# A change to a kernel

A Trainium2 kernel in raw Bass. Each change is traced through the code before it is run; then its result is given, and at the end why.

## The inputs

From the reference program:

~~~python
D_MODEL = 1024
BATCH = 1
SEQ = 256
DEPTH = 2
HEAD_DIM = 64
DIL_PAIRS = ((128, 1), (512, 4), (2048, 16))
N_DIL_GROUPS = len(DIL_PAIRS)
DIL_HEADS_PER_GROUP = 4
DIL_HEADS = N_DIL_GROUPS * DIL_HEADS_PER_GROUP
SB_HEADS = 4
DIL_WIDTH = DIL_HEADS * HEAD_DIM
SB_WIDTH = SB_HEADS * HEAD_DIM
DIL_OUT_WIDTH = DIL_HEADS_PER_GROUP * HEAD_DIM
N_BRANCHES = 2
IN_COLS = 3 * DIL_WIDTH + 3 * SB_WIDTH + N_BRANCHES * D_MODEL
D_FF = 2816
CONV_WIDTH = 3
ROPE_THETA = 500000.0
ROPE_DIM = HEAD_DIM // 4
Q_BLOCK = 128
NORM_EPS = 1e-5
MAX_POS_OFFSET = 4096
MASK_VALUE = -1e30
DEPTH_2 = 1
D_MIX = D_MODEL
GDN_WIDTH = D_MIX // 2
GDN_HEAD_DIM = 128
GDN_HEADS = GDN_WIDTH // GDN_HEAD_DIM
GDN_CHUNK = 64
LRU_WIDTH = D_MIX - GDN_WIDTH
LRU_BLOCKS = 8
LRU_BLOCK_DIM = LRU_WIDTH // LRU_BLOCKS
LRU_C = 8.0
CONV_WIDTH_2 = 4
D_FF_2 = 4 * D_MODEL
EPS = 1e-6
SPLIT_SIZES = (3 * GDN_WIDTH, GDN_WIDTH, GDN_HEADS, GDN_HEADS, LRU_WIDTH, LRU_WIDTH)
IN_COLS_2 = sum(SPLIT_SIZES)
def setup_inputs(seed=0):
    out = dict(first_inputs(seed))
    for name, value in second_inputs(seed + 1).items():
        if name != "x":
            out[name + "_2"] = value
    return out
def setup_inputs(seed=0):
    import zlib
    import numpy as np
    out = dict(_drawn_inputs(seed))
    spreads = {}
    factors = {'conv_b': 3.338,
     'norm_mix_w_2': 3.584,
     'gdn_norm_w_2': 18.183,
     'lru_conv_b_2': 10.263,
     'lru_gate_a_b_2': 200.0,
     'lru_gate_x_b_2': 64.0,
     'norm_mlp_w_2': 11.406,
     'final_norm_w_2': 21.888}
    for name, (base, spread) in spreads.items():
        noise = np.random.default_rng([zlib.crc32(name.encode()), seed]).standard_normal(out[name].shape)
        drawn = base * np.exp(spread * noise) if base else spread * noise
        out[name] = __import__('jax').numpy.asarray(drawn.astype(out[name].dtype))
    for name, factor in factors.items():
        out[name] = (out[name] * factor).astype(out[name].dtype)
    return out
~~~

## The kernel

This version passes the check below. Parts that the changes do not touch are left out, as marked.

~~~python
from contextlib import ExitStack
import numpy as np
import concourse.bass as bass
from concourse import mybir
F32 = mybir.dt.float32
F32R = mybir.dt.float32r
I32 = mybir.dt.int32
ACT = mybir.ActivationFunctionType
ALU = mybir.AluOpType
P = 128
T = 256
NB = T // P
D = 1024
KD = D // P
# ... lines 15 to 32 left out
LRU_C = 8.0
GELU_C = float(np.sqrt(2.0 / np.pi))
HALF = P // 2
LEVELS = 7
FF2_TILES = 4 * D // P
HID = 12
TICK0 = 8
SCRATCH = 14976
POOL_SLABS = {(2, "in"): (3, 4), (2, "out", "lru"): (3,), (2, "out", "gdn"): (0,), (2, "up", 0): (2,)}
for _l in range(DEPTH):
# ... lines 43 to 48 stand in the diff
ROUND = 1.5 * 2 ** 23
def short(x, bits):
    m, e = np.frexp(x)
    return float(np.ldexp(np.round(m * 2 ** bits), int(e) - bits))
_A = short(2 * np.pi, 10)
_B = short(2 * np.pi - _A, 10)
TWO_PI = (_A, _B, float(2 * np.pi - _A - _B))
PI_BELOW = float(np.nextafter(np.float32(np.pi), np.float32(0)))
SLOTS = 3
RAWS = 2
IDLE_TURNS = 16
SLAB = 2048
RING = 3
# ... lines 62 to 67 left out
def constants():
# ... lines 69 to 79 left out
    for base in (0, HEAD):
        for i in range(ROPE // 2):
            inv[base + i], inv[base + ROPE // 2 + i] = -freq[i], freq[i]
# ... lines 83 to 142 left out
def lru_blocks(a):
    out = np.zeros((P, 2, LT, P), np.float32)
    for n, name in enumerate(("lru_gate_a_w_2", "lru_gate_x_w_2")):
# ... lines 146 to 149 left out
class Slab:
    def __init__(self, n, stage, src, chunks, cols, index):
        self.n, self.stage, self.src, self.chunks, self.cols, self.index = n, stage, src, chunks, cols, index
        self.tiles = []
        self.freed = None
class Plan:
    def __init__(self, w):
        self.slabs = []
        self.stages = {}
        self.readers = []
        self.kinds = []
        self.counts = {}
        self.firsts = 0
        for l in range(DEPTH):
            win = w["w_in"][l]
            order = [("s", 3 * DIL_W), ("s", 3 * DIL_W + SB_W), ("v", 3 * DIL_W + 2 * SB_W)]
            order += [("rope", 256 * i) for i in range(6)]
            order += [("vd", 2 * DIL_W + 256 * i) for i in range(3)]
            order += [("gate", 3 * DIL_W + 3 * SB_W + 256 * i) for i in range(8)]
            for kind, c in order:
# ... lines 170 to 178 stand in the diff
                for j in range(n // 2):
                    c = (f0 + 2 * j) * P
                    self.add((l, "up", half), w["w_up"][l][:, c:c + 256], "fa")
                    self.add((l, "up", half), w["w_up"][l][:, FF + c:FF + c + 256], "fb")
                self.down((l, "down", half), w["w_down"][l], f0, n)
        win = w["w_in_2"][0]
        gw = 512
        order = [("ba", 4 * gw)] + [("conv", 256 * i) for i in (2, 3, 0, 1)]
        order += [("lconv", 4 * gw + 8 + 256 * i) for i in range(2)] + [("conv", 256 * i) for i in (4, 5)]
        order += [("lg", 5 * gw + 8 + 256 * i) for i in range(2)]
        order += [("z", 3 * gw + 256 * i) for i in range(2)]
        for kind, c in order:
            self.add((2, "in"), win[:, c:c + (8 if kind == "ba" else 256)], kind)
        for s in self.stages[(2, "in")]:
            s.conv = {1: 4, 2: 6, 3: 0, 4: 2, 5: 12, 6: 14, 7: 8, 8: 10}.get(s.index)
        for half, r in (("lru", GH * P), ("gdn", 0)):
            for c in range(4):
                self.add((2, "out", half), w["w_out_2"][0][r:r + LT * P, 256 * c:256 * c + 256], "xs")
        for half, (f0, n) in enumerate(PARTS2):
# ... lines 198 to 203 left out
        for s in self.slabs:
            if s.tiles:
                s.freed = ("main_tile", s.tiles[-1] + 1)
# ... lines 207 to 213 left out
    def add(self, stage, src, kind):
        rows, cols = src.shape
        index = len(self.stages.setdefault(stage, []))
        s = Slab(len(self.slabs), stage, src, rows // P, cols, index)
        s.kind = kind
        self.slabs.append(s)
        self.stages[stage].append(s)
        if kind:
            for _ in range(1 if kind == "ba" else 2):
                self.tile(s, kind)
# ... lines 224 to 233 left out
    READERS = {"s": ["s_tile"], "rope": ["q_swap", "q_cos"], "v": ["v_tile"], "vd": ["v_tile"], "gate": ["gate_raw"], "pa": ["ya_gated"],
               "pb": ["yb_gated"], "x": ["x_tile"], "xs": ["x_tile"], "fa": ["a_tile"], "fb": ["h_tile"], "conv": ["c_conv", "c_silu"],
# ... lines 236 to 239 left out
    def place(self):
        self.banks, self.at = [], []
        room = 0
        for t, kind in enumerate(self.kinds):
            if not room or kind in self.ALONE:
                self.banks.append([])
                room = 1 if kind in self.ALONE else 2
# ... lines 247 to 249 left out
    def tile(self, slab, kind):
        slab.tiles.append(len(self.readers))
        self.kinds.append(kind)
        pairs = []
        for name in self.READERS[kind]:
            self.counts[name] = self.counts.get(name, KD if name == "x_tile" else 0) + 1
            pairs.append((name, self.counts[name]))
        self.readers.append(pairs)
class Count:
    def __init__(self):
        self.covered, self.taken, self.sent = {}, {}, {}
    def due(self, name, value):
        fresh = value > self.covered.get(name, 0)
        if fresh:
            self.covered[name] = value
        return fresh
    def next(self, name, k=1):
        self.taken[name] = self.taken.get(name, 0) + k
        return self.taken[name]
    def one(self, name):
        self.sent[name] = self.sent.get(name, 0) + 1
        return 1
SEMS = [
    "load_consts", "load_rest", "load_params", "load_x0", "load_x1", "load_x2", "load_x3", "load_pos", "load_rows", "load_lru", "stored",
    "slab_in0", "slab_in1", "slab_in2",
    "split_hi", "split_lo", "pool_lo", "main_tile", "first_piece",
# ... lines 276 to 279 left out
    "hid_hi", "hid_lo",
    "gate_raw", "gate", "ya_gated", "yb_gated", "mixed",
# ... lines 282 to 291 left out
def build(nc, w, consts_d, params_d, lru_d, out):
    plan = Plan(w)
    with ExitStack() as ctx:
        S = {n: ctx.enter_context(nc.semaphore(n)) for n in SEMS}
# ... lines 296 to 313 left out
        psum = ctx.enter_context(nc.psum_tensor("psum", [P, 8, 512], F32))
        def C(name, a=0, b=None):
            at, n = CONST_COLS[name]
            return cst[:, at + a:at + (n if b is None else b)]
# ... lines 318 to 328 left out
        def tl(buf, i, n=T):
            return buf[:, i * n:(i + 1) * n]
        cut = Carve()
        x_in = scratch[:, 0:NB * D]
        qk = cut(12 * T)
        s_t = cut(4 * T)
        v_tok = cut(NB * 1024)
        gates = cut(16 * T)
        prob = cut(2 * 768)
        pT = cut(2 * 768)
# ... lines 339 to 345 stand in the diff
        cut = Carve()
        qkv = cut(12 * T)
        z_t, lru_x, lru_g = cut(4 * T), cut(4 * T), cut(4 * T)
        mats = cut(4096)
        attn = cut(1024)
        v_tk = cut(1024)
        norm_rows = cut(1024)
        state = cut(512)
        cbuf = cut(4 * (T + 3))
        AT, XT, MM = (tl(mats, i, 1024) for i in range(3))
# ... lines 356 to 364 left out
        def flat(bank, a, b):
            return psum_flat[:, bank * 512 + a:bank * 512 + b]
        psum_flat = psum[:, :, :].rearrange("p a b -> p (a b)")
        def part(buf, s):
            i = s.n % SLOTS
            return buf[:, i * SLAB:i * SLAB + s.chunks * s.cols]
        def main_bank(t):
            n, half = plan.at[t]
            return psum[:, n % RING, half * T:(half + 1) * T]
        def whole_bank(t):
            return psum[:, plan.at[t][0] % RING, :]
        def turned(m):
            return psum[:, BANK_SC + m % 4, 0:T]
        def paired(t):
            return plan.banks[plan.at[t][0]][-1] + 1
# ... lines 380 to 383 left out
        def hid_lo(i):
# ... lines 385 to 387 left out
        def hid_parts(first=0):
            return lambda i: (hid_hi(first + i), hid_lo(first + i))
        def by_chunk(buf, s):
            return part(buf, s).rearrange("p (k c) -> p k c", k=s.chunks)
        def heads(buf, n=P):
            return buf.rearrange("p (h c) -> p h c", c=n)
# ... lines 394 to 406 left out
        def prob_of(u):
            return tl(prob, u % 2, 512)
        def pT_of(u):
            return tl(pT, u % 2, 512)
        def loss_of(h):
            return tl(pT, h % 2, 512)[:, 0:384]
        def attn_of(h):
            return tl(prob, h % 2, 512)[:, 0:384]
# ... lines 415 to 426 left out
        def mat(buf, b, h):
            return buf[:, b * 512 + h * P:b * 512 + h * P + P]
# ... lines 429 to 437 left out
        def inner(buf, b, h):
            return buf[:, b * T + h * HALF:b * T + (h + 1) * HALF]
# ... lines 440 to 443 left out
        def _(eng):
            q = Count()
            eng.dma_start(cst[:, 0:EARLY], consts_d[:, 0:EARLY]).then_inc(S["load_consts"], 16)
            for s in plan.slabs:
# ... lines 448 to 466 left out
                if s.stage == (2, "up", 0) and s.index == 3:
                    if q.due("x_tile", KD + 24 * DEPTH + 2 * KD):
                        eng.wait_ge(S["x_tile"], KD + 24 * DEPTH + 2 * KD)
                    if q.due("hid_lo", LO_BEFORE_MLP):
                        eng.wait_ge(S["hid_lo"], LO_BEFORE_MLP)
                    eng.dma_start(gain_rows, w["final_norm_w_2"].unsqueeze(0).to_broadcast([P, D]))\
                        .then_inc(S["load_rows"], 16)
            for n, (b, half) in enumerate(Y_ORDER):
                if q.due("y_tile", n + 1):
                    eng.wait_ge(S["y_tile"], n + 1)
                eng.dma_start(out[0, b * P:(b + 1) * P, half * 512:(half + 1) * 512],
                              tl(y_out, n, 512)).then_inc(S["stored"], 16)
            eng.wait_ge(S["stored"], 16 * len(Y_ORDER))
        @block.tensor
        def _(pe):
# ... lines 482 to 490 stand in the diff
                                pe.wait_ge(S[name], value)
                name, value = s.low
                if q.due(name, value):
# ... lines 494 to 500 stand in the diff
                        middle()
                    ends = last and k == s.chunks - 1
                    if plan.kinds[t] in plan.WIDE:
                        i = act[2] + k0 + k
                        mul(whole_bank(t), hi[:, k, c], hid_pair(i), first and k == 0, False)
                        mm = mul(main_bank(t), lo[:, k, c], hid_hi(i), False, ends)
                        continue
                    ah, al = act[0](k0 + k)
                    if s.kind == "ba":
                        ps = main_bank(t)[0:s.cols, :]
                        trio = [(hi[:, k, :], ah), (hi[:, k, :], al), (lo[:, k, :], ah)]
                    elif s.kind in ("v", "vd"):
                        ps = main_bank(t)
                        if s.kind == "vd":
                            ah, al = by_parity(ah)[:, j, :], by_parity(al)[:, j, :]
                        else:
                            ah, al = ah[:, c], al[:, c]
                        trio = [(ah, hi[:, k, :]), (al, hi[:, k, :]), (ah, lo[:, k, :])]
                    else:
                        ps = main_bank(t)
# ... lines 521 to 527 stand in the diff
                for j, t in enumerate(s.tiles):
                    main_tile(s, t, j, act, base, middle=lambda: amid(2 * s.index + j))
                    between(2 * s.index + j)
            def down(stage, base, n):
                for s in plan.stages[stage]:
                    last = s.index % 2 == 1
                    tiles = s.tiles if last else plan.slabs[s.n + 1].tiles
                    for j, t in enumerate(tiles):
                        mm = main_tile(s, t, j, hid, base, 0 if not last else n // 2, not last, last)
                    if not last:
                        mm.then_inc(S["first_piece"], 1)
            def stat(two=False):
                kinds = 2 if two else 1
                pe.wait_ge(S["sq_added"], q.next("sq_added", (KD - 2) * kinds))
                for n in range(kinds):
                    mul(psum[:, BANK_T + n, 0:T], C("ones"), SUMS[n], True, False).then_inc(S["stat_sum"], 1)
                pe.wait_ge(S["square"], q.next("square", KD * kinds))
# ... lines 545 to 557 left out
            hid = (hid_parts(), "hid_lo", 0)
            xg_base = hid_base = 0
# ... lines 560 to 564 left out
            def raw_chunk(s, k, tiles):
# ... lines 566 to 569 left out
                for j in tiles:
                    t = s.tiles[j]
                    mm = mul(main_bank(t), by_chunk(raw, s)[:, k, j * P:j * P + P], tl(xg_full, k),
                             k == 0 and plan.at[t][1] == 0, k == KD - 1)
                    if k == KD - 1:
                        mm.then_inc(S["main_tile"], 1)
# ... lines 576 to 587 left out
            for l in range(DEPTH):
# ... lines 589 to 624 left out
                def dil_a(pu):
# ... lines 626 to 631 left out
                    for g, (at, keys) in enumerate(((0, T), (T, P), (T + P, P))):
                        for u in (2 * pu, 2 * pu + 1):
# ... lines 634 to 636 left out
                            k0 = 0 if g == 0 else qb * P
                            mm = mul(psum[:, BANK_SC + u % 2, at:at + keys], tl(qk, tile)[rows, qb * P:qb * P + P],
                                     tl(qk, 6 + tile)[rows, k0:k0 + keys])
# ... lines 640 to 652 left out
                def dil_c(pu):
# ... lines 654 to 657 left out
                    if q.due("hid_lo", hid_base + 2):
                        pe.wait_ge(S["hid_lo"], hid_base + 2)
                    h0, qb = units(2 * pu)
                    c = T * (h0 // 2) + qb * P
                    for i, (g, kb) in enumerate(dil_blocks(qb)):
# ... lines 663 to 668 left out
                for s in plan.stages[(l, "in")]:
# ... lines 670 to 688 left out
                            token_factor(2 * l + 1, True)
                    if s.raw:
                        for j in range(2):
                            if s.n:
                                for k in range(KD):
                                    raw_chunk(s, k, (j,))
                            between(2 * s.index + j)
                    else:
                        slab_two(s, xg, xg_base, between)
# ... lines 698 to 708 stand in the diff
                    for s in plan.stages[(l, "up", half)]:
                        slab_two(s, xg, xg_base, lambda i: stat() if i == half == 0 else None)
                    down((l, "down", half), hid_base, n)
                    hid_base += n
                xg_base += KD
            def wide(buf, i):
                return buf[:, i:i + 1].to_broadcast([buf.shape[0], P])
            def each_head(bank, lhsT, rhs):
                for h in range(GH):
                    mm = mul(psum[:, bank, h * P:h * P + P], lhsT(h), rhs(h))
                return mm
            def turn_heads(bank, src):
                for h in range(GH):
                    mm = nc.tensor.transpose(psum[:, bank, h * P:h * P + P], src(h), C("ident"))
# ... lines 723 to 738 left out
            def norm_sums(first, src, read):
# ... lines 740 to 742 left out
                for c in range(4):
                    if q.due("e_square", first + c + 1):
                        pe.wait_ge(S["e_square"], first + c + 1)
                    mul(psum[0:8, BANK_O, 0:T], C("pick", 7 - c, 15 - c), tl(src, c), c == 0, c == 3)\
                        .then_inc(S["d_sum"], 1)
            def spread(bank, rows):
                for n, c in enumerate(rows):
                    mm = mul(psum[:, bank, n * T:n * T + T], wide(C("ident")[0:8, :], c), N_RS)
# ... lines 751 to 770 left out
            def turn_blocks(bank, src):
                for h in range(GH):
                    for half, rows in enumerate(HALVES):
                        mm = mul(psum[rows, bank, h * HALF:(h + 1) * HALF], src(h, half), diagonal(C("ident"), half))
# ... lines 775 to 780 left out
            def level_ax(lv):
                for b in range(NB):
                    if q.due("e_x", 2 * (lv - 1) + b + 1):
                        pe.wait_ge(S["e_x"], 2 * (lv - 1) + b + 1)
                    for h in range(GH):
# ... lines 786 to 789 left out
                        for half, rows in enumerate(HALVES):
# ... lines 791 to 793 left out
            def level_x(lv):
                for b in range(NB):
# ... lines 796 to 799 left out
                    for h in range(GH):
# ... lines 801 to 804 left out
                        for half, rows in enumerate(HALVES):
# ... lines 806 to 848 left out
            last = 2 * (LEVELS - 1)
            def new_first():
                if q.due("e_xt", last - 1):
                    pe.wait_ge(S["e_xt"], last - 1)
# ... lines 853 to 861 left out
            def predicted():
                if q.due("e_state", 1):
                    pe.wait_ge(S["e_state"], 1)
                if q.due("e_xt", last):
                    pe.wait_ge(S["e_xt"], last)
# ... lines 867 to 887 left out
            for s in plan.stages[(2, "in")]:
# ... lines 889 to 942 left out
            for s in plan.stages[(2, "out", "lru")]:
                slab_two(s, (hid_parts(GH), "hid_lo", GH), hid_base, lambda i: spread_out() if i == 2 else None)
            hid_base += LT
            for s in plan.stages[(2, "out", "gdn")]:
                slab_two(s, hid, hid_base, lambda i: None)
            hid_base += GH
            for half, (f0, n) in enumerate(PARTS2):
                for s in plan.stages[(2, "up", half)]:
                    slab_two(s, xg, xg_base, lambda i: stat() if i == half == 0 else None)
                down((2, "down", half), hid_base, n)
                hid_base += n
            for n, (b, half) in enumerate(Y_ORDER):
                if q.due("x_tile", X_TOTAL - 4 * (1 - half)):
                    pe.wait_ge(S["x_tile"], X_TOTAL - 4 * (1 - half))
                if n == 2:
                    stat()
                for i in range(4):
                    mm = nc.tensor.transpose(psum[:, Y_BANKS[n], i * P:i * P + P],
                                             tl(xt, 4 * half + i)[:, b * P:b * P + P], C("ident"))
                mm.then_inc(S["y_turned"], 1)
            token_factor(7)
        @block.scalar
# ... lines 965 to 970 stand in the diff
                if n >= len(plan.slabs):
                    return
                s = plan.slabs[n]
                assert not s.raw
                if q.due(f"slab_in{n % SLOTS}", 16 * (n // SLOTS + 1)):
                    act.wait_ge(S[f"slab_in{n % SLOTS}"], 16 * (n // SLOTS + 1))
                if n >= SLOTS:
                    name, value = plan.slabs[n - SLOTS].freed
                    if q.due(name, value):
                        act.wait_ge(S[name], value)
                f(part(w_hi, s), part(raw, s), ACT.Copy).then_inc(S["split_hi"], 1)
# ... lines 982 to 986 left out
            def square_room(m, kinds=1, n=0):
                adds, sums = kinds * (KD - 2), 2 * kinds
                if m == 0:
# ... lines 990 to 993 left out
                    if n == kinds - 1:
                        q.next("sq_added", adds)
                        q.next("stat_sum", sums)
# ... lines 997 to 999 left out
            def prep(m, gain, square_gain=None):
                act.wait_ge(S["x_tile"], q.next("x_tile"))
# ... lines 1002 to 1006 left out
            def guess():
                act.preload_act_table_set(LOGEXP)
                act.wait_ge(S["var"], q.next("var"))
# ... lines 1010 to 1012 left out
            def hid_high(i, src):
                f(hid_hi(i), src, ACT.Copy).then_inc(S["hid_hi"], 1)
            act.preload_act_table_set(LOGEXP)
# ... lines 1016 to 1022 left out
            for m in range(KD):
                q.next("x_tile")
# ... lines 1025 to 1028 left out
            for l in range(DEPTH):
                guess()
                slabs = plan.stages[(l, "in")]
                for s in slabs:
# ... lines 1033 to 1057 left out
                    def take(s):
                        if s.kind in ("v", "vd"):
                            first = 0 if s.kind == "v" else NB
                            for j, t in enumerate(s.tiles):
                                if q.due("main_tile", paired(t)):
                                    act.wait_ge(S["main_tile"], paired(t))
# ... lines 1064 to 1066 left out
                                f(tl(v_tok, j, 1024)[:, v0:v0 + T], main_bank(t), ACT.Copy,
                                  scale=rtok[:, first + j:first + j + 1]).then_inc(S["v_tile"], 1)
                    if tick == 0:
                        act.preload_act_table_set(LOGEXP)
# ... lines 1071 to 1082 left out
                    if tick == 4:
                        if q.due("sb_out", 4 * (l + 1)):
                            act.wait_ge(S["sb_out"], 4 * (l + 1))
                        for i in range(2):
                            hid_high(8 + i, tl(psum[:, BANK_O, :], i))
                    if tick <= 0:
                        take(s)
                        split(s.n + SLOTS)
                        if l == 0 and s.index == 1:
                            if q.due("angle", 1):
                                act.wait_ge(S["angle"], 1)
                            f(SIN, SINR, ACT.Sin).then_inc(S["sine"], 1)
                            f(COS, SINR, ACT.Sin, scale=0.5).then_inc(S["sine"], 1)
# ... lines 1096 to 1116 stand in the diff
                for s in plan.stages[(l, "out")]:
                    for j in range(2):
                        prep(2 * s.index + j, lambda m: col(f"norm_ffn{l}", m))
                    split_behind(s, 4)
                guess()
                for half, (f0, n) in enumerate(PARTS1):
                    for s in plan.stages[(l, "up", half)]:
                        for j in range(2):
                            i = f0 + s.index // 2 * 2 + j
                            r = i % 4
                            if s.kind == "fa":
                                act.wait_ge(S["a_tile"], q.next("a_tile"))
# ... lines 1129 to 1133 left out
                            else:
                                act.wait_ge(S["h_tile"], q.next("h_tile"))
                                hid_high(i - f0, tl(h32, r))
                        if s.kind == "fa":
                            split(s.n + SLOTS)
                            for j in range(2):
                                r = (f0 + s.index // 2 * 2 + j) % 4
                                act.wait_ge(S["a_conv"], q.next("a_conv"))
# ... lines 1142 to 1146 left out
                    for s in plan.stages[(l, "down", half)]:
                        if s.index == 7 and half == len(PARTS1) - 1:
                            split(s.n - 1 + SLOTS)
                        if s.index % 2 == 1:
                            for j in range(2):
                                m = s.index // 2 * 2 + j
                                if half < len(PARTS1) - 1:
                                    act.wait_ge(S["x_tile"], q.next("x_tile"))
# ... lines 1155 to 1174 left out
            def row_guess():
                act.preload_act_table_set(LOGEXP)
                act.wait_ge(S["e_var"], q.next("e_var"))
# ... lines 1178 to 1219 left out
            def tap(s):
                act.wait_ge(S["c_tile"], q.next("c_tile", 2))
                for j, t in enumerate(s.tiles):
                    c = s.conv + j
                    lru = c >= 12
                    f(main_bank(t), tl(cbuf, c % 4, T + 3)[:, 3:],
                      ACT.Identity, scale=col("lru_conv", 3 * LT + c - 12) if lru else col("gdn_conv", 36 + c),
                      bias=col("lru_conv_b", c - 12) if lru else zero_col).then_inc(S["c_tap"], 1)
            def silu(s):
                if q.due("c_conv", 2 * s.index):
                    act.wait_ge(S["c_conv"], 2 * s.index)
                for j, t in enumerate(s.tiles):
                    f(tl(qkv, s.conv + j), main_bank(t), ACT.Silu).then_inc(S["c_silu"], 1)
            guess()
            for s in plan.stages[(2, "in")]:
# ... lines 1235 to 1239 left out
                if n == 1:
# ... lines 1241 to 1263 left out
                    act.wait_ge(S["var"], q.next("var"))
# ... lines 1265 to 1267 left out
                if n == 2:
                    tap(s)
                    silu(plan.stages[(2, "in")][1])
# ... lines 1271 to 1288 left out
                if n == 5:
                    act.preload_act_table_set(LOGEXP)
# ... lines 1291 to 1359 left out
                if n == 12:
# ... lines 1361 to 1363 left out
                    for t in range(LT):
                        if q.due("l_h", t + 1):
                            act.wait_ge(S["l_h"], t + 1)
                        hid_high(GH + t, tl(l_scan, t))
                    row_guess()
                    split(s.n + SLOTS)
            for s in plan.stages[(2, "out", "lru")]:
                if s.index == 0:
                    for i in range(4):
                        act.wait_ge(S["z_tile"], q.next("z_tile"))
                        f(tl(z_t, i), tl(z_t, i), ACT.Silu).then_inc(S["z_silu"], 1)
                split(s.n + SLOTS)
                if s.index == 1:
                    for h in range(GH):
                        if q.due("e_h", h + 1):
                            act.wait_ge(S["e_h"], h + 1)
                        hid_high(h, tl(z_t, h))
            q.next("x_tile", KD)
            for s in plan.stages[(2, "out", "gdn")]:
# ... lines 1383 to 1386 left out
            for half, (f0, n) in enumerate(PARTS2):
                for s in plan.stages[(2, "up", half)]:
                    for i in range(2 * s.index - 2, 2 * s.index + 2 * (s.index == n // 2 - 1)):
                        if i >= 0:
                            act.wait_ge(S["r_square"], q.next("r_square"))
                            hid_high(i, tl(h32, (f0 + i) % 4))
                    split(s.n + SLOTS)
                for s in plan.stages[(2, "down", half)]:
                    if s.index % 2 == 1:
                        for j in range(2):
                            m = s.index // 2 * 2 + j
                            act.wait_ge(S["x_tile"], q.next("x_tile"))
# ... lines 1399 to 1404 left out
        def _(dve):
# ... lines 1406 to 1409 left out
            def split(n):
                if n >= len(plan.slabs) or plan.slabs[n].low[0] != "split_lo":
                    return
                s = plan.slabs[n]
                if q.due("split_hi", n + 1 - RAWS):
                    dve.wait_ge(S["split_hi"], n + 1 - RAWS)
                v.tensor_tensor(part(w_lo, s), part(raw, s), part(w_hi, s).bitcast(F32), ALU.subtract)\
                    .then_inc(S["split_lo"], 1)
            def x_low(m, gain):
                dve.wait_ge(S["xg_hi"], q.next("xg_hi"))
                stt(tl(xg_lo, m), tl(xt, m), gain(m), tl(xg_hi, m).bitcast(F32), ALU.mult, ALU.subtract)\
                    .then_inc(S["xg_lo"], 1)
            def x_add(m, t):
                if q.due("main_tile", paired(t)):
                    dve.wait_ge(S["main_tile"], paired(t))
                if plan.kinds[t] == "xs":
                    v.tensor_tensor(tl(xt, m), tl(xt, m), main_bank(t), ALU.add).then_inc(S["x_tile"], 1)
                    return
                bank = whole_bank(t)
                v.tensor_tensor(tl(xt, m), tl(xt, m), bank[:, 0:T], ALU.add).then_inc(S["dve_step"], q.one("dve_step"))
                dve.wait_ge(S["dve_step"], q.sent["dve_step"])
                v.tensor_tensor(tl(xt, m), tl(xt, m), bank[:, T:2 * T], ALU.add).then_inc(S["x_tile"], 1)
            def x_stage(slabs, gain, ahead=2):
                for s in slabs:
                    for j, t in enumerate(s.tiles):
                        m = t - first_tile(slabs)
                        x_add(m, t)
                        if gain and j and s is slabs[-2] and len(slabs) == 4:
# ... lines 1438 to 1442 left out
                    elif s is slabs[-1]:
# ... lines 1444 to 1447 left out
                    elif s is not slabs[-2] and not (len(slabs) == 4 and s.index == 1):
                        split(s.n + SLOTS)
            def first_tile(slabs):
                return next(s.tiles[0] for s in slabs if s.tiles)
# ... lines 1452 to 1462 left out
            def norm(n, eps):
                variance(n, eps)
                dve.wait_ge(S["rs_guess"], q.next("rs_guess"))
# ... lines 1466 to 1472 left out
            def hid_low(i, src):
                dve.wait_ge(S["hid_hi"], q.next("hid_hi"))
                v.tensor_tensor(hid_lo(i), src, hid_hi(i).bitcast(F32), ALU.subtract).then_inc(S["hid_lo"], 1)
# ... lines 1476 to 1506 left out
            for m in range(KD):
                dve.wait_ge(S["xg_hi"], q.next("xg_hi"))
# ... lines 1509 to 1515 left out
            for l in range(DEPTH):
# ... lines 1517 to 1545 left out
                slabs = plan.stages[(l, "in")]
                for s in slabs:
                    tick = s.index - TICK0
                    def take(s):
                        for j, t in enumerate(s.tiles):
                            i = 2 * s.index + j
                            ps = main_bank(t)
                            if s.kind == "s":
                                if q.due("main_tile", paired(t)):
                                    dve.wait_ge(S["main_tile"], paired(t))
                                stt(tl(s_t, i), ps, HEAD ** -0.5 if i < 2 else 1.0, RSTD, ALU.mult, ALU.mult)\
                                    .then_inc(S["s_tile"], 1)
                            if s.kind == "rope":
                                r = 12 * l + i - 6
                                if q.due("main_tile", paired(t)):
                                    dve.wait_ge(S["main_tile"], paired(t))
# ... lines 1562 to 1565 left out
                            if s.kind == "gate":
                                if q.due("main_tile", paired(t)):
                                    dve.wait_ge(S["main_tile"], paired(t))
                                v.tensor_tensor(tl(gates, i - 24), ps, RSTD, ALU.mult).then_inc(S["gate_raw"], 1)
# ... lines 1570 to 1577 left out
                    if tick == 4:
                        if q.due("hid_hi", q.taken.get("hid_hi", 0) + 2):
                            dve.wait_ge(S["hid_hi"], q.taken.get("hid_hi", 0) + 2)
                        for i in range(2):
                            hid_low(8 + i, tl(psum[:, BANK_O, :], i))
# ... lines 1583 to 1597 left out
                    if s.index == 2:
                        if l == 0:
                            cosine()
                        v.tensor_tensor(COSR, COS, RSTD, ALU.mult).then_inc(S["dve_step"], q.one("dve_step"))
                        v.tensor_tensor(SINR, SIN, RSTD, ALU.mult).then_inc(S["dve_step"], q.one("dve_step"))
                        dve.wait_ge(S["dve_step"], q.sent["dve_step"])
                take(slabs[-1])
                if q.due("hid_hi", q.taken["hid_hi"] + 2):
                    dve.wait_ge(S["hid_hi"], q.taken["hid_hi"] + 2)
                for i in range(2):
# ... lines 1608 to 1628 stand in the diff
                x_stage(plan.stages[(l, "out")], lambda m: col(f"norm_ffn{l}", m))
                stats += 2
                norm(stats, EPS1)
                for r in range(4):
                    v.memset(tl(AB, r, T + 2)[:, 0:2], 0.0).then_inc(S["dve_step"], q.one("dve_step"))
                for half, (f0, n) in enumerate(PARTS1):
                    for s in plan.stages[(l, "up", half)]:
                        for j, t in enumerate(s.tiles):
                            r = (f0 + s.index // 2 * 2 + j) % 4
                            if q.due("main_tile", paired(t)):
                                dve.wait_ge(S["main_tile"], paired(t))
                            ps = main_bank(t)
                            if s.kind == "fa":
                                v.tensor_tensor(tl(AB, r, T + 2)[:, 2:], ps, RSTD, ALU.mult).then_inc(S["a_tile"], 1)
                            else:
                                dve.wait_ge(S["a_scaled"], q.next("a_scaled"))
                                v.tensor_tensor(tl(h32, r), ps, tl(s_scaled, r), ALU.mult).then_inc(S["h_tile"], 1)
                        for j in range(2):
                            i = f0 + s.index // 2 * 2 + j
                            r = i % 4
                            if s.kind == "fa":
                                dve.wait_ge(S["a_tap"], q.next("a_tap"))
# ... lines 1651 to 1659 left out
                            else:
                                hid_low(i - f0, tl(h32, r))
                        split(s.n + SLOTS)
                    last = half == len(PARTS1) - 1
                    gain = None
                    if last:
                        gain = (lambda m: col(f"norm_mix{l + 1}", m)) if l < DEPTH - 1 else (lambda m: gfg2[:, m:m + 1])
                    x_stage(plan.stages[(l, "down", half)], gain, 1 if last and l == DEPTH - 1 else 2)
# ... lines 1668 to 1677 left out
            split(plan.stages[(2, "in")][2].n)
            dve.wait_ge(S["var"], q.sent["var"])
            dve.wait_ge(S["rs_guess"], q.next("rs_guess"))
            newton(VAR, GUESS, TMP, RSTD, "rstd")
            dve.wait_ge(S["rstd"], q.sent["rstd"])
            t_ba = plan.stages[(2, "in")][0].tiles[0]
            if q.due("main_tile", paired(t_ba)):
                dve.wait_ge(S["main_tile"], paired(t_ba))
            v.tensor_tensor(N_VAR, main_bank(t_ba)[0:8, :], RSTD[0:8, :], ALU.mult).then_inc(S["b_rows"], 1)
            ba_v = ba.rearrange("p (b c) -> p b c", b=NB)
            def take(s, j):
                t = s.tiles[j]
                if q.due("main_tile", paired(t)):
                    dve.wait_ge(S["main_tile"], paired(t))
                ps = main_bank(t)
                if s.kind in ("conv", "lconv"):
                    v.tensor_tensor(tl(cbuf, (s.conv + j) % 4, T + 3)[:, 3:], ps, RSTD, ALU.mult).then_inc(S["c_tile"], 1)
                if s.kind == "z":
                    v.tensor_tensor(tl(z_t, 2 * (s.index - 11) + j), ps, RSTD, ALU.mult).then_inc(S["z_tile"], 1)
                if s.kind == "lg":
                    v.tensor_tensor(tl(lru_g, 2 * (s.index - 9) + j), ps, RSTD, ALU.mult)\
                        .then_inc(S["lg_tile"], q.one("lg_tile"))
            def convolve(s):
                dve.wait_ge(S["c_tap"], q.next("c_tap", 2))
                for j, t in enumerate(s.tiles):
                    c = s.conv + j
                    lru = c >= 12
                    dst = main_bank(t)
# ... lines 1706 to 1725 left out
            def row_rs():
                dve.wait_ge(S["e_guess"], q.next("e_guess"))
# ... lines 1728 to 1804 left out
            def level_mask(lv):
                for b in range(NB):
                    dve.wait_ge(S["d_ax"], q.next("d_ax"))
# ... lines 1808 to 1816 left out
            def level_add(lv):
                for b in range(NB):
                    dve.wait_ge(S["d_x"], q.next("d_x"))
# ... lines 1820 to 1855 left out
            def final_gain(first, count):
                for m in range(first, first + count):
# ... lines 1858 to 1886 left out
            slabs = plan.stages[(2, "in")]
            for s in slabs:
# ... lines 1889 to 1923 left out
                if n == 12:
                    unit_out()
                    dve.wait_ge(S["l_h"], q.sent["l_h"])
                    for t in range(LT):
                        hid_low(GH + t, tl(l_scan, t))
# ... lines 1929 to 1934 left out
                if n == 2:
                    dve.wait_ge(S["rs_guess"], q.next("rs_guess"))
# ... lines 1937 to 1952 left out
                if s.kind in ("conv", "lconv"):
# ... lines 1954 to 1958 left out
            slabs = plan.stages[(2, "out", "lru")]
            for s in slabs:
# ... lines 1961 to 1979 left out
                if n == 2:
                    dve.wait_ge(S["e_h"], q.sent["e_h"])
                    for h in range(GH):
                        hid_low(h, tl(z_t, h))
                split(s.n + SLOTS)
            x_stage(plan.stages[(2, "out", "gdn")], lambda m: col("norm_mlp", m))
            stats += 2
            norm(stats, EPS2)
            for half, (f0, n) in enumerate(PARTS2):
                for s in plan.stages[(2, "up", half)]:
                    for j, t in enumerate(s.tiles):
                        i = f0 + 2 * s.index + j
                        if q.due("main_tile", paired(t)):
                            dve.wait_ge(S["main_tile"], paired(t))
                        if q.due("r_square", i - 3):
                            dve.wait_ge(S["r_square"], i - 3)
                        stt(tl(y_conv, i % 4), main_bank(t), 0.0, RSTD, ALU.max, ALU.mult)\
                            .then_inc(S["r_tile"], 1)
                    for i in range(2 * s.index - 2, 2 * s.index + 2 * (s.index == n // 2 - 1)):
                        if i >= 0:
                            hid_low(i, tl(h32, (f0 + i) % 4))
                    split(s.n + SLOTS)
                x_stage(plan.stages[(2, "down", half)], None)
# ... lines 2003 to 2007 left out
            for n, (b, half) in enumerate(Y_ORDER):
# ... lines 2009 to 2013 left out
        def _(pool):
            q = Count()
            g = nc.gpsimd
            def split(stage, first=0, end=None):
                for s in plan.stages[stage][first:end]:
                    if s.low[0] == "pool_lo":
                        if q.due("split_hi", s.n + 1 - RAWS):
                            pool.wait_ge(S["split_hi"], s.n + 1 - RAWS)
                        g.tensor_tensor(part(w_lo, s), part(raw, s), part(w_hi, s).bitcast(F32), ALU.subtract)\
                            .then_inc(S["pool_lo"], 1)
            def add_squares(kinds=1):
                before, sums = q.taken.get("square", 0), q.taken.get("stat_sum", 0)
                q.next("square", KD * kinds)
                q.next("stat_sum", 2 * kinds)
# ... lines 2028 to 2037 left out
            for l in range(DEPTH):
                split((l, "in"), 0, 3)
                for r in range(12):
                    swap = tl(rope_swap, r % 2)
                    pool.wait_ge(S["q_swap"], 12 * l + r + 1)
                    g.tensor_tensor(swap, swap, SINR, ALU.mult).then_inc(S["q_sin"], 1)
                    if q.due("q_cos", 12 * l + r + 1):
                        pool.wait_ge(S["q_cos"], 12 * l + r + 1)
                    pool.wait_ge(S["q_sin"], 12 * l + r + 1)
                    g.tensor_tensor(parted(tl(qk, r)), parted(tl(qk, r)), by_parity(swap), ALU.add).then_inc(S["q_tile"], 1)
# ... lines 2048 to 2057 stand in the diff
                split((l, "up", 0))
                for i in range(FF_TILES):
                    pool.wait_ge(S["a_silu"], q.next("a_silu"))
                    if q.due("h_tile", FF_TILES * l + i - 3):
                        pool.wait_ge(S["h_tile"], FF_TILES * l + i - 3)
                    if q.due("rstd", 2 * l + 2):
                        pool.wait_ge(S["rstd"], 2 * l + 2)
                    g.tensor_tensor(tl(s_scaled, i % 4), tl(s_silu, i % 4), RSTD, ALU.mult).then_inc(S["a_scaled"], 1)
                add_squares(2 if l == DEPTH - 1 else 1)
            if q.due("e_decay", 1):
# ... lines 2068 to 2084 left out
            for i in range(FF2_TILES):
                pool.wait_ge(S["r_tile"], q.next("r_tile"))
                if q.due("hid_lo", LO_BEFORE_MLP + i - 3):
                    pool.wait_ge(S["hid_lo"], LO_BEFORE_MLP + i - 3)
# ... lines 2089 to 2096 left out
def kernel(**inputs):
# ... lines 2098 to 2103 left out
    for name in (*DIRECT, *packed):
        v = np.ascontiguousarray(packed[name] if name in packed else a[name])
        arrays[f"in_{name}"] = v
        aps[name] = nc.dram_tensor(f"in_{name}", v.shape, mybir.dt.from_np(v.dtype), kind="ExternalInput").ap()
    out = nc.dram_tensor("out", (1, T, D), F32, kind="ExternalOutput").ap()
# ... lines 2109 to 2111 left out
~~~

## The check

Each version is built for the chip and then run in the instruction-level simulator with its race detector on. The run must end, and the outputs must be finite and agree with the reference within bounds. A version can fail by a data race, a semaphore race, a deadlock, NaN or inf, wrong values, a read of memory that it has not written, or a refusal by the build. The simulator fills memory that was never written with NaN and refuses most reads of bytes that still belong to an earlier tile. The race detector takes semaphore waits and drains, with what follows from them, as order. Queue order serves between TensorE's matmuls and transposes, except in the row-tile case below; on another engine it does not order a compute instruction's write after an earlier compute instruction's read, whatever the distance. It also counts as data races, when nothing orders them, two engines on one PSUM bank and 32-partition quadrant, reads included; two matmuls from different row tiles of one tiling mode into one bank and quadrant; and two Pool instructions in which different Q7 cores both read or both write the same 16 partitions, the cores being counted from each operand's start partition. A wait on an engine's compute instruction covers its earlier compute instructions. Most reads of SBUF or PSUM bytes last written under another tensor's name are refused, padding included.

## Change 1, to the kernel above

~~~diff
--- before.py
+++ after.py
@@ -43,6 +43,9 @@
     POOL_SLABS.update({(_l, "in"): (2, *range(11, 20)), (_l, "proj"): (0, 1), (_l, "out"): (2,), (_l, "up", 0): (2,)})
 POOL_SLABS[(0, "in")] = range(11, 20)
 X_TOTAL = KD * (1 + 3 * DEPTH + 2 + len(PARTS2))
+PROJ_ORDER = [("pb", 0), ("pb", 1)]
+for _m in range(KD):
+    PROJ_ORDER += [("pa", _m)] + ([("pb", _m + 2)] if _m + 2 < KD else [])
 PER_LAYER = 4 + KD + FF_TILES
 MIX_BASE = [PER_LAYER * l + 4 for l in range(DEPTH)]
 LO_BEFORE_MLP = PER_LAYER * DEPTH + KD
@@ -170,9 +173,8 @@
                 self.add((l, "in"), win[:, c:c + 256], kind)
             self.add((l, "proj"), w["w_proj_a"][l], None)
             self.add((l, "proj"), w["w_proj_b"][l], None)
-            for m in range(KD):
-                self.tile(self.slabs[-2], "pa")
-                self.tile(self.slabs[-1], "pb")
+            for kind, m in PROJ_ORDER:
+                self.tile(self.slabs[-2 if kind == "pa" else -1], kind)
             for c in range(4):
                 self.add((l, "out"), w["w_out"][l][:, 256 * c:256 * c + 256], "x")
             for half, (f0, n) in enumerate(PARTS1):
@@ -339,7 +341,7 @@
         sb_log = cut(2 * 384)
         rope_swap = gates[:, 0:2 * T]
         xg_full = gates[:, 4 * T:4 * T + KD * T]
-        mixA, mixB, mix32 = prob[:, 0:2 * T], prob[:, 2 * T:4 * T], prob[:, 4 * T:6 * T]
+        mixA, mixB, mix32 = prob[:, 0:2 * T], pT[:, 0:4 * T], prob[:, 4 * T:6 * T]
         cut = Carve()
         AB = cut(4 * (T + 2))
         y_conv, s_silu, s_scaled, h32 = cut(4 * T), cut(4 * T), cut(4 * T), cut(4 * T)
@@ -482,9 +484,10 @@
             q = Count()
             def mul(ps, lhsT, rhs, start=True, stop=True):
                 return nc.tensor.matmul(ps, lhsT, rhs, start=start, stop=stop, skip_group_check=True)
-            def main_tile(s, t, j, act, base, k0=0, first=True, last=True, middle=None):
+            def main_tile(s, t, j, act, base, k0=0, first=True, last=True, middle=None, chunks=None):
+                chunks = chunks or range(s.chunks)
                 bank, half = plan.at[t]
-                if first and half == 0 and bank >= RING:
+                if first and chunks[0] == 0 and half == 0 and bank >= RING:
                     for before in plan.banks[bank - RING]:
                         for name, value in plan.readers[before]:
                             if q.due(name, value):
@@ -494,7 +497,7 @@
                     pe.wait_ge(S[name], value)
                 hi, lo = by_chunk(w_hi, s), by_chunk(w_lo, s)
                 c = slice(j * P, j * P + P)
-                for k in range(s.chunks):
+                for k in chunks:
                     if q.due(act[1], base + k0 + k + 1):
                         pe.wait_ge(S[act[1]], base + k0 + k + 1)
                     if middle and k == s.chunks // 2:
@@ -521,7 +524,7 @@
                         trio = [(hi[:, k, c], ah), (hi[:, k, c], al), (lo[:, k, c], ah)]
                     for i, (a, b) in enumerate(trio):
                         mm = mul(ps, a, b, first and k == 0 and i == 0 and half == 0, ends and i == 2)
-                if last:
+                if last and chunks[-1] == s.chunks - 1:
                     mm.then_inc(S["main_tile"], 1)
                 return mm
             def slab_two(s, act, base, between, amid=lambda i: None):
@@ -698,11 +701,17 @@
                 dil_c(3)
                 xg_base += KD
                 sa, sbr = plan.stages[(l, "proj")]
-                for m in range(KD):
-                    main_tile(sa, sa.tiles[m], m, (hid_parts(10), "hid_lo", 10), hid_base + 2)
-                    main_tile(sbr, sbr.tiles[m], m, (hid_parts(8), "hid_lo", 8), hid_base)
+                for kind, m in PROJ_ORDER:
+                    if kind == "pa":
+                        main_tile(sa, sa.tiles[m], m, (hid_parts(10), "hid_lo", 10), hid_base + 2)
+                    else:
+                        main_tile(sbr, sbr.tiles[m], m, (hid_parts(8), "hid_lo", 8), hid_base)
                 hid_base += 4
-                for s in plan.stages[(l, "out")]:
+                so = plan.stages[(l, "out")]
+                for chunks in (range(0, KD - 3), range(KD - 3, KD)):
+                    for j, t in enumerate(so[0].tiles):
+                        main_tile(so[0], t, j, hid, hid_base, chunks=chunks)
+                for s in so[1:]:
                     slab_two(s, hid, hid_base, lambda i: None)
                 hid_base += KD
                 for half, (f0, n) in enumerate(PARTS1):
@@ -965,6 +974,7 @@
         def _(act):
             q = Count()
             LOGEXP = "natural_log_exp_and_others"
+            SIGMOID = "sigmoid_and_others"
             def f(out_, in_, func, **kw):
                 return nc.scalar.activation(out_, in_, func, **kw)
             def split(n):
@@ -1096,21 +1106,24 @@
                     elif tick >= 2:
                         take(slabs[s.index - 1])
                         split(slabs[s.index - 1].n + SLOTS)
+                act.preload_act_table_set(SIGMOID)
                 if q.due("dil_out", 8 * (l + 1)):
                     act.wait_ge(S["dil_out"], 8 * (l + 1))
                 for i in range(2):
                     f(by_parity(hid_hi(10 + i)), parted(tl(psum[:, BANK_O, :], i)), ACT.Copy).then_inc(S["hid_hi"], 1)
-                split(slabs[-1].n + SLOTS)
-                for m in range(KD):
-                    for i in (m, KD + m):
+                def gate(m):
+                    for i in (KD + m, m):
                         if q.due("gate_raw", 16 * (l + 1)):
                             act.wait_ge(S["gate_raw"], 16 * (l + 1))
                         f(tl(gates, i), tl(gates, i), ACT.Sigmoid, bias=col(f"b_gate{l}", i)).then_inc(S["gate"], 1)
-                    if m:
-                        act.wait_ge(S["mixed"], q.next("mixed"))
-                        hid_high(m - 1, tl(mix32, (m - 1) % 2))
-                act.wait_ge(S["mixed"], q.next("mixed"))
-                hid_high(KD - 1, tl(mix32, (KD - 1) % 2))
+                for m in range(3):
+                    gate(m)
+                split(slabs[-1].n + SLOTS)
+                for m in range(KD):
+                    if m + 3 < KD:
+                        gate(m + 3)
+                    act.wait_ge(S["mixed"], q.next("mixed"))
+                    hid_high(m, tl(mix32, m % 2))
                 sa, sbr = plan.stages[(l, "proj")]
                 split(sa.n + SLOTS)
                 split(sbr.n + SLOTS)
@@ -1608,21 +1621,23 @@
                     dve.wait_ge(S["hid_hi"], q.next("hid_hi"))
                     v.tensor_tensor(by_parity(hid_lo(10 + i)), parted(tl(psum[:, BANK_O, :], i)),
                                     by_parity(hid_hi(10 + i).bitcast(F32)), ALU.subtract).then_inc(S["hid_lo"], 1)
-                split(slabs[-1].n + SLOTS)
                 sa, sbr = plan.stages[(l, "proj")]
-                for m in range(KD):
-                    if q.due("mixed", KD * l + m - 1):
-                        dve.wait_ge(S["mixed"], KD * l + m - 1)
-                    for s, buf, i, name in ((sa, mixA, m, "ya_gated"), (sbr, mixB, KD + m, "yb_gated")):
-                        t = s.tiles[m]
-                        if q.due("main_tile", paired(t)):
-                            dve.wait_ge(S["main_tile"], paired(t))
-                        if q.due("gate", 16 * l + 2 * m + (1 if s is sa else 2)):
-                            dve.wait_ge(S["gate"], 16 * l + 2 * m + (1 if s is sa else 2))
-                        v.tensor_tensor(tl(buf, m % 2), main_bank(t), tl(gates, i), ALU.mult)\
-                            .then_inc(S[name], q.one(name))
-                    if m:
-                        hid_low(m - 1, tl(mix32, (m - 1) % 2))
+                for kind, m in PROJ_ORDER:
+                    if q.due("mixed", KD * l + m - (1 if kind == "pa" else 3)):
+                        dve.wait_ge(S["mixed"], KD * l + m - (1 if kind == "pa" else 3))
+                    t = (sa if kind == "pa" else sbr).tiles[m]
+                    if q.due("main_tile", paired(t)):
+                        dve.wait_ge(S["main_tile"], paired(t))
+                    if q.due("gate", 16 * l + 2 * m + (2 if kind == "pa" else 1)):
+                        dve.wait_ge(S["gate"], 16 * l + 2 * m + (2 if kind == "pa" else 1))
+                    if kind == "pa":
+                        v.tensor_tensor(tl(mixA, m % 2), main_bank(t), tl(gates, m), ALU.mult).then_inc(S["ya_gated"], 1)
+                        if m:
+                            hid_low(m - 1, tl(mix32, (m - 1) % 2))
+                    else:
+                        v.tensor_tensor(tl(mixB, m % 4), main_bank(t), tl(gates, KD + m), ALU.mult).then_inc(S["yb_gated"], 1)
+                    if (kind, m) == ("pa", 3):
+                        split(slabs[-1].n + SLOTS)
                 hid_low(KD - 1, tl(mix32, (KD - 1) % 2))
                 split(sa.n + SLOTS)
                 split(sbr.n + SLOTS)
@@ -2048,10 +2063,10 @@
                 split((l, "in"), 3)
                 split((l, "proj"))
                 for m in range(KD):
-                    pool.wait_ge(S["yb_gated"], q.next("yb_gated"))
+                    pool.wait_ge(S["ya_gated"], q.next("ya_gated"))
                     if q.due("hid_lo", MIX_BASE[l] + m - 1):
                         pool.wait_ge(S["hid_lo"], MIX_BASE[l] + m - 1)
-                    g.tensor_tensor(tl(mix32, m % 2), tl(mixA, m % 2), tl(mixB, m % 2), ALU.add)\
+                    g.tensor_tensor(tl(mix32, m % 2), tl(mixA, m % 2), tl(mixB, m % 4), ALU.add)\
                         .then_inc(S["mixed"], 1)
                 split((l, "out"))
                 add_squares()
~~~

### Trace

1. The diff, hunk by hunk.
 - `PROJ_ORDER`: 16 entries, giving the order of the projection tiles.
 - `Plan`: `pa`/`pb` tiles are created in that order, which changes banks, `readers` and `freed`.
 - `mixB` moves from `prob[:, 2T:4T]` to `pT[:, 0:4T]`, four slots.
 - `main_tile` gains `chunks`, touching the ring wait, the k loop and the `main_tile` increment.
 - TensorE: the projection follows `PROJ_ORDER`; the first `out` slab runs chunks 0-4 of both tiles, then chunks 5-7.
 - ScalarE: sigmoid set preload, gate order reversed in each pair, three gates ahead, split moved.
 - VectorE: new multiply order, new `mixed` and `gate` thresholds, `mixB` slot `m % 4`, split after `("pa", 3)`.
 - Pool: waits on `ya_gated`, reads `mixB` slot `m % 4`.

2. The order expands to pb0 pb1 | pa0 pb2 | pa1 pb3 | pa2 pb4 | pa3 pb5 | pa4 pb6 | pa5 pb7 | pa6 pa7. That is each of `pa` and `pb` for m=0..7, eight each. The input stage has 3+6+3+8=20 slabs of two tiles, so the pairing starts even; the bars show the bank pairs. The list, the TensorE loop and the VectorE loop all use this one order. Hence `plan.readers` counts (`ya_gated` 1..8, `yb_gated` 1..8 in layer 0) equal the VectorE increments, and `main_tile` still rises by tile number.

3. Could a shared bank lose has_written bits? In bank (pa0, pb2), the start flag is `first and k == 0 and i == 0 and half == 0`, so only pa0 sets it. The Trainium skill says a later group's first matmul finds clear bits and overwrites on disjoint columns. pb2 uses columns 256-511. VectorE reads pa0 only after `paired(t)`, which is pb2's count, so no read meets TensorE's writes in that bank. Bank (pa2, pb4) reuses the ring place of (pb0, pb1), and its first tile waits for `yb_gated` 2. The rule holds for the mixed pairs as well.

4. Slab release: `s.freed = ("main_tile", s.tiles[-1] + 1)` gives pa7 for `sa`, pb7 for `sbr`. ScalarE splits `sa.n + SLOTS` first, taking the larger count, so the smaller one is already covered. Each value is the true last use of its slab.

5. `mixB` in `pT`: `pT` is 1536 columns and 4T is 1024, so it fits with no growth. `mixA` is `prob` 0-511 and `mix32` is 1024-1535, disjoint. Does attention still read `pT` when pb0 is gated? VectorE first waits for `paired(pb0)`, the completion of pb1, and TensorE issues `dil_c(3)` before any projection tile. Matmuls complete in program order by the Trainium skill's TensorE page, so those reads are finished, and the engine writes that fed them precede them. The MLP carve ends at 1032 + 4*1024 = 5128 columns, below `pT`, which begins at 11776 of the carve. The next layer's attention comes after `mixed`, `hid_hi` and the residual chain.

6. Slot reuse. For pa m the wait is `mixed` >= 8l+m-1, meaning Pool has done m-2, the last reader of slot m%2. For pb m it is 8l+m-3, meaning Pool has done m-4, the last reader of slot m%4. Trips: pb4 waits 1 (Pool 0 done), pa2 waits 1, pb7 waits 4 (Pool 3), pa7 waits 6 (Pool 5). In layer 1 pb0 asks for 5, already met. Each reuse has an explicit cross-engine edge.

7. Does Pool see `mixB` when it waits only for `ya_gated`? VectorE issues pb m before pa m in every case: pb0 before pa0, pb7 before pa6 and pa7. Waiting on pa m covers earlier VectorE instructions under the check. `mix32` slot m%2 waits `MIX_BASE[l] + m - 1`, which is hid_low(m-2); that itself waited for ScalarE's hid_high(m-2). Both readers are covered.

8. Gates: ScalarE now does `KD + m` and then `m`, counts 2m+1 and 2m+2. VectorE asks 2m+1 for pb, indexing `KD + m`, and 2m+2 for pa, indexing `m`. For m=0 that is 1 and 2, for m=7 it is 15 and 16. Index and threshold match.

9. Is there a cycle? ScalarE: gates 0-2, split(out0), gate 3, wait mixed 1, hid_high 0, gate 4, wait mixed 2, and so on. VectorE: pb0 (gate 1), pb1 (3), pa0 (2), pb2 (5), pa1 (4), hid_low 0. gate(2) is already issued. Pool 0 needs pa0 only, so mixed 1 arrives, then hid_high 0 and hid_low 0. In the middle, pb5 needs gate 11, issued before ScalarE waits for mixed 3, whose Pool 2 needs pa2, issued before pb5. At the end pa7 needs mixed 6, so Pool 5, so pa5 and hid_low 3, both earlier; the trailing hid_low 7 needs mixed 8 from pa7. No instruction waits for something behind itself.

10. Moved split: slabs[-1].n+3 is the first `out` slab. ScalarE issues its high split before gate 3, and pa3 needs gate 8, so VectorE's `split_hi` wait after pa3 is fed. ScalarE's own wait there is the last gate slab's `main_tile`, issued by TensorE before the projections. Its raw load depends on Pool's splits, which precede the mix loop. TensorE needs this `split_lo` only after all projection tiles, so it cannot block pa3. Reuse of `w_lo` by VectorE is ordered through `split_hi`.

11. Chunked out tiles: (0..4) on x0, x1, then (5..7) on x0, x1. `down` already accumulates kind-x tiles through `whole_bank`, and `x_add` reads both 256-column halves, so each x tile owns a bank. The `ALONE`/`WIDE` definitions are left out. Start comes only at k==0, stop and increment only when `chunks[-1] == s.chunks - 1`, so `main_tile` rises by one for x0, then one for x1. Ring waits occur at chunk 0: x0 on (pa4, pb6), x1 on (pa5, pb7). VectorE gates those without needing out tiles. Chunk k waits `hid_lo` base+k+1, so chunk 7 waits for hid_low 7. Other callers pass None and get the full range; `down` has k0 unaffected.

12. Sigmoid preload: the Trainium skill names `sigmoid_and_others`, and says cheap functions such as copy are in every set. Following printed calls are Copy and Sigmoid until `guess()` loads LOGEXP; `prep`'s body is left out. No wrong table shows.

13. New operands are fp32 SBUF or VectorE's single PSUM input; Pool touches SBUF only. The riskiest new access is the write of `mixB` over `pT`, closed by `dve.wait_ge(S["main_tile"], paired(t))` at first use and by the `m - 3` threshold at reuse. No fault was found on any printed path, so the forecast is a pass, with remaining risk in the left-out lines.

Verdict before the run: it passes the check (chance of passing: 89 in 100).

### Result

The version passed the check.

## Why change 1 passed

A near version failed with a data race:

~~~text
PsumBankConflict: PSUM bank conflict (core 0): DVE READ(psum) and the earlier PE WRITE(psum) both use PSUM bank 2, partitions 0-31, and nothing orders them: the earlier instruction is PE instruction #1062 and engine DVE is only synchronized with PE instructions through #1056.
Prior Instruction I-1635 :  PE Matmult out=[dt.float32@psum_set+1280:[[4096, 128], [1, 256]]] in=[dt.float32r@sb_hid_both_set+4608:[[6144, 128], [1, 256]], dt.float32r@sb_w_lo_set+1152:[[6144, 128], [1, 128]]] start_tensor_calc=False stop_tensor_calc=True tile_size=(128, 128) tile_position=(0, 0)  update:S[main_tile]++1
[cut]
~~~

From that version to this one:

~~~diff
--- before.py
+++ after.py
@@ -1627,6 +1627,6 @@
                         dve.wait_ge(S["mixed"], KD * l + m - (1 if kind == "pa" else 3))
                     t = (sa if kind == "pa" else sbr).tiles[m]
-                    if q.due("main_tile", t + 1):
-                        dve.wait_ge(S["main_tile"], t + 1)
+                    if q.due("main_tile", paired(t)):
+                        dve.wait_ge(S["main_tile"], paired(t))
                     if q.due("gate", 16 * l + 2 * m + (2 if kind == "pa" else 1)):
                         dve.wait_ge(S["gate"], 16 * l + 2 * m + (2 if kind == "pa" else 1))
~~~

The weakest place is the VectorE read of a projection tile while TensorE fills the other half of its bank. The new order pairs the tiles (pb0, pb1), (pa0, pb2) ... (pa5, pb7), (pa6, pa7), each pair sharing one bank. TensorE sends `main_tile` once per tile, so `t + 1` for a first half says nothing about the second. The line that keeps it right is `dve.wait_ge(S["main_tile"], paired(t))`, which waits for the bank's last tile.

The near version waited on `t + 1` and failed. The PE write starts at `psum_set+1280`, which is bank 2, column 256, the second half. VectorE was synchronized only through #1056, and the write is #1062: six matmuls later, one tile of 2 chunks times 3. The weight offset 1152 is 1024 + 128, chunk 1 and tile 1 of a 1024-column slab. With layer 0's pair at bank index 20 and 20 % 3 = 2, the pair is likely pb0's read against pb1's last write.

The deciding rule is in the message and in the Trainium skill's PSUM page: two engines on one bank and 32-partition quadrant must be ordered, even at disjoint columns.

Slot reuse in `mixB` is kept by the `m - 3` threshold, since `mixed` at m-3 means Pool has finished m-4.

On a chip. No chip run of this version is shown, and a pass in the simulator leaves that open.

The trace in hindsight. The forecast was right. Step 3 decided it: it states that VectorE reads pa0 only after `paired(t)`, so no read meets TensorE's writes in that bank. Step 5 states the same wait for pb0, and the near version's conflict is of the kind that these two steps exclude. Step 13 named the `mixB` write as riskiest, yet quoted the same wait. The bank pairs, gate counts 1 to 16, `mixed` thresholds, the 11776 and 5128 column figures and the ring places of the first `out` tiles all recount. Steps 5, 11 and 12 leaned in part on left-out lines: the attention accesses to `pT`, `ALONE`/`WIDE`, and the body of `prep`. The pass settles these for the simulator only.

To carry over. When PSUM tiles share a bank and their order or pairing changes, check that every VectorE or ScalarE read is ordered against each TensorE write to the same bank and 32-partition quadrant, not merely against those of its own tile.
